# A change to a kernel

A Trainium2 kernel in raw Bass. Each change is traced through the code before it is run; then its result is given, and at the end why.

## The inputs

From the reference program:

~~~python
D_MODEL = 1024
BATCH = 1
SEQ = 256
DEPTH = 2
DEC_BATCH = 8
DEC_SEQ = 8
PAST_LEN = 256
PAGE_SIZE = 128
N_A_LAYERS = DEPTH // 2
N_B_LAYERS = DEPTH - N_A_LAYERS
A_HEADS = 8
A_DV = D_MODEL // A_HEADS
A_DK = A_DV // 2
A_HK = A_HEADS * A_DK
A_HV = A_HEADS * A_DV
A_PROJ = 2 * A_HK + 2 * A_HV + 2 * A_HEADS
MLSTM_CHUNK = 64
B_HEADS = 8
B_HD = D_MODEL // B_HEADS
B_HW = B_HEADS * B_HD
MOBA_BLOCK = 256
MOBA_TOPK = 3
PROMPT_Q_BLOCK = 16
D_FF = 2816
EPS = 1e-6
kernel_name = "yoco_mlstm_moba_macaron_step"
F32 = jnp.float32
_drawn_inputs = setup_inputs
def setup_inputs(seed: int = 0) -> dict:
    key = jax.random.key(seed)
    ks = jax.random.split(key, 24)
    n_pages = PAST_LEN // PAGE_SIZE
    n_pool = (DEC_BATCH * n_pages * 5) // 4
    nrm = jax.random.normal
    x_prompt = nrm(ks[0], (BATCH, SEQ, D_MODEL), F32)
    x_sample = nrm(ks[1], (DEC_BATCH, DEC_SEQ, D_MODEL), F32)
    state_c = 0.1 * nrm(ks[2], (N_A_LAYERS, DEC_BATCH, A_HEADS, A_DK, A_DV), F32)
    state_n = 0.1 * nrm(ks[3], (N_A_LAYERS, DEC_BATCH, A_HEADS, A_DK), F32)
    state_m = 0.5 * nrm(ks[4], (N_A_LAYERS, DEC_BATCH, A_HEADS), F32)
    cache_k = nrm(ks[5], (n_pool, PAGE_SIZE, B_HEADS, B_HD), F32)
    cache_v = nrm(ks[6], (n_pool, PAGE_SIZE, B_HEADS, B_HD), F32)
    page_table = jax.random.permutation(ks[7], n_pool)[:DEC_BATCH * n_pages].reshape(DEC_BATCH, n_pages).astype(jnp.int32)
    g_norm = 1.0 + 0.02 * nrm(ks[8], (DEPTH, 3, D_MODEL), F32)
    w_ffn_in = nrm(ks[9], (DEPTH, 2, D_MODEL, 2 * D_FF), F32) * D_MODEL ** -0.5
    w_ffn_out = nrm(ks[10], (DEPTH, 2, D_FF, D_MODEL), F32) * D_FF ** -0.5
    w_in_a = nrm(ks[11], (N_A_LAYERS, D_MODEL, A_PROJ), F32) * D_MODEL ** -0.5
    b_gate_a = jnp.concatenate([0.1 * nrm(ks[12], (N_A_LAYERS, A_HEADS), F32),
                                3.0 + 0.1 * nrm(ks[13], (N_A_LAYERS, A_HEADS), F32)], axis=-1)
    g_head_a = 1.0 + 0.02 * nrm(ks[14], (N_A_LAYERS, A_HV), F32)
    w_out_a = nrm(ks[15], (N_A_LAYERS, A_HV, D_MODEL), F32) * A_HV ** -0.5
    g_kv = 1.0 + 0.02 * nrm(ks[16], (D_MODEL,), F32)
    w_kv = nrm(ks[17], (D_MODEL, 2 * B_HW), F32) * D_MODEL ** -0.5
    w_q_b = nrm(ks[18], (N_B_LAYERS, D_MODEL, B_HW), F32) * D_MODEL ** -0.5
    w_out_b = nrm(ks[19], (N_B_LAYERS, B_HW, D_MODEL), F32) * B_HW ** -0.5
    g_final = 1.0 + 0.02 * nrm(ks[20], (D_MODEL,), F32)
    return {"x_prompt": x_prompt, "x_sample": x_sample, "state_c": state_c, "state_n": state_n,
            "state_m": state_m, "cache_k": cache_k, "cache_v": cache_v, "page_table": page_table,
            "g_norm": g_norm, "w_ffn_in": w_ffn_in, "w_ffn_out": w_ffn_out, "w_in_a": w_in_a,
            "b_gate_a": b_gate_a, "g_head_a": g_head_a, "w_out_a": w_out_a, "g_kv": g_kv,
            "w_kv": w_kv, "w_q_b": w_q_b, "w_out_b": w_out_b, "g_final": g_final}
def setup_inputs(seed=0):
    import zlib
    import numpy as np
    out = dict(_drawn_inputs(seed))
    spreads = {}
    factors = {'g_head_a': 5.491, 'g_kv': 8.074, 'g_final': 8.649}
    for name, (base, spread) in spreads.items():
        noise = np.random.default_rng([zlib.crc32(name.encode()), seed]).standard_normal(out[name].shape)
        drawn = base * np.exp(spread * noise) if base else spread * noise
        out[name] = __import__('jax').numpy.asarray(drawn.astype(out[name].dtype))
    for name, factor in factors.items():
        out[name] = (out[name] * factor).astype(out[name].dtype)
    return out
~~~

## The kernel

This version passes the check below. Parts that the changes do not touch are left out, as marked.

~~~python
from contextlib import ExitStack
import concourse.bass as bass
from concourse import mybir
D = 1024
KT = D // 128
TP, NB, TS = 256, 8, 8
NS = NB * TS
T = TP + NS
FF = 2816
FK = FF // 128
HALF = FK // 2
H = 8
# ... lines 13 to 15 left out
NPG = PAST // PAGE
# ... lines 17 to 28 left out
P_G, P_HEAD, P_BI, P_BF = 0, 64, 72, 73
P_COLS = 74
N_A0, N_A1, N_A2, N_KV, N_B0, N_B1, N_B2, N_FIN = range(8)
# ... lines 32 to 35 left out
        self.eng, self.sem, self.n = eng, sem, 0
# ... lines 37 to 40 left out
def trunk_program(nc, w_in, w_out, w_a, w_oa, w_kv, w_q, w_ob, w_gate, xp_in, con_in, row_in,
# ... lines 42 to 47 left out
    with ctx:
        def sb(name, shape, dt=f32, where=ctx):
            return where.enter_context(nc.sbuf_tensor(name, shape, dt))
        def sem(name):
            return ctx.enter_context(nc.semaphore(name))
# ... lines 53 to 62 left out
        norm_room = sb("norm_room", [128, 4 * T])
        sq_hi, sq_lo = norm_r[:, 2 * T:3 * T], norm_r[:, 3 * T:4 * T]
        diag = norm_room[:, 2 * T:2 * T + 384]
        root, sqsum = norm_room[:, 0:T], norm_room[:, T:2 * T]
        sq = norm_room[:, 2 * T:4 * T].rearrange("p (s t) -> p s t", s=2)
        work = sb("work", [128, 6 * T])
        with ExitStack() as own:
            hs = sb("hs", [128, KT, 128], f32r, own)
# ... lines 71 to 76 stand in the diff
        v_tok = sb("v_tok", [128, 3, H, DV + 1])
        con = sb("con", [128, C_COLS])
        row_room = sb("row_room", [128, R_COLS])
        row = row_room[0:8, :]
        xp = sb("xp", [128, P_COLS + KT * T])
        par, x = xp[:, 0:P_COLS], xp[:, P_COLS:].rearrange("p (k t) -> p k t", k=KT)
        ones_r = sb("ones_r", [128, 128], f32r)
# ... lines 84 to 88 left out
        with ExitStack() as ov:
            with ExitStack() as own:
# ... lines 91 to 94 left out
                kwm = sb("kwm", [NS, 2, 4, DK], f32, own)
                rows = sb("rows", [128, T + 2 * TS], f32, own)
# ... lines 97 to 133 left out
        rooms = [[page_k[:, 0:1024], page_k[:, 1024:2048]], [keys_room[:, 0:1024], keys_room[:, 1024:2048]],
                      [row_room[:, 0:1024], norm_room[:, 0:1024]]]
        for at in (PAIR, 3 * PAIR):
            rooms.append([split_room[:, at:at + 1024], split_room[:, at + 1024:at + 2048]])
        ident, ones = con[:, C_ID:C_ID + 128], ones_r[:, :].bitcast(f32)
        spread_ident = ident.rearrange("p (a x) -> p a x", a=4)[:, :, 0:2 * TS]
        bank = [ctx.enter_context(nc.psum_tensor(f"bank{i}", [128, 512], f32)) for i in range(8)]
        score_bank = (bank[5], bank[1])
        state_part = [b[:, at:at + DV + 1] for b, at in ((bank[7], 0), (bank[7], 129), (bank[2], 129), (bank[2], 258))]
# ... lines 143 to 176 left out
        sq_done = sem("squares_done")
        sum_done = sem("square_sum_done")
# ... lines 179 to 190 left out
        y_gained = sem("y_chunk_times_gain")
        y_turned = sem("y_tile_transposed")
        y_gained_last = sem("y_last_chunk_tile_times_gain")
        x_last = sem("x_last_chunk_tile_ready")
        sq_last = sem("last_squares_tile_done")
        tok_total = sem("token_totals_done")
        tok_factor = sem("token_factors_of_y_done")
# ... lines 198 to 203 stand in the diff
        gates_mm = sem("gates_multiplied")
        wg_gained = sem("gate_weights_times_gain")
        g_parts = sem("gate_partial_sums_copied")
        g_sum = sem("gate_sums_done")
        f_moved = sem("forget_rows_moved")
        abs_done = sem("gate_abs_done")
        ln_done = sem("gate_log_done")
# ... lines 211 to 280 left out
        at = 0
        U_FFN[0] = at; at += FFN_UNITS
        U_A = at; at += QKV_UNITS + O_UNITS
        U_OA = at; at += 4
        U_FFN[1] = at; at += FFN_UNITS
        U_KV = at; at += 8
        U_FFN[2] = at; at += FFN_UNITS
        U_Q = at; at += 4
        U_OB = at; at += 4
        U_FFN[3] = at; at += FFN_UNITS
        U_END = at
# ... lines 292 to 296 left out
        P_OA = P_A + 4
        P_KV = P_OA + FK
        P_Q = P_KV + 4 + FK
        P_OB = P_Q + 4
        P_FFN = [0, P_OA, P_KV + 4, P_OB]
        HALVES = {1: ((10, 0),), 2: ((10, 1),), 3: ((11, 0),), 4: ((11, 1),), 5: ((12, 0),), 6: ((12, 1),),
                  7: ((13, 0), (13, 1))}
# ... lines 304 to 321 stand in the diff
        def raw_piece(q):
            k, e = PIECES[q]
            return raw[:, 0, 256 * k:256 * e].rearrange("p (c k x) -> p c k x", c=2, k=e - k)
        sq_room = k_all
        block = ctx.enter_context(nc.Block())
        def out_bank(h):
            return bank[7] if h < H - 1 else bank[3]
# ... lines 329 to 346 left out
        def _(sp):
# ... lines 348 to 356 left out
            def ffn(f):
# ... lines 358 to 377 left out
                with sp.Fori(0, (FK - RAW) // RAW) as i:
# ... lines 379 to 400 left out
            def page_of(c, j):
                at = NPG * (c % NB) + j
                page = sp.value_load(pages[0:1, at:at + 1], min_val=0, max_val=kc_in.shape[0] - 1)
# ... lines 404 to 438 left out
            for t in range(3):
                sp.wait_ge(y_even, t + 1)
                sp.wait_ge(y_odd, t + 1)
                if t < 2:
                    sp.dma_start(y_out[128 * t:128 * t + 128, :], raw[:, t, 0:D]).then_inc(s_y, 16)
                else:
                    sp.dma_start(y_out[TP:T, :].rearrange("t (s c) -> (t s) c", s=2), raw[:, t, 0:D // 2]
# ... lines 446 to 451 left out
        def _(pe):
            def passes(out, wh, wl, mh, ml, first, last):
                pe.matmul(out, wh, mh, start=first, stop=False)
                pe.matmul(out, wh, ml, start=False, stop=False)
                return pe.matmul(out, wl, mh, start=False, stop=last)
            def chunk(out, s, c, first=0):
                for kt in range(first, KT):
# ... lines 459 to 464 left out
            def split_at_kt(count):
                return lambda kt: pe.wait_ge(hl_done, count + kt + 1)
# ... lines 467 to 487 left out
            def units(u, p, first, end, **kw0):
                for k in range(first, end):
                    pair_unit(u + k, p + k, u + k, p + k, **(kw0 if k == first else {}))
            def units_to_x(u, p, xbase, first, end, h_wait=None, begun=0):
                for k in range(first, end):
                    pair_unit(u + k, p + k, u + k, p + k, h_wait if k == 0 else None,
                              added=xbase + 2 * k - 2 if k >= 2 else None, last_of_h=(k == end - 1),
                              begun=begun if k == 1 else 0)
            def total(j):
                if j == 0:
                    pe.wait_ge(sum_first, 1)
                    pe.wait_ge(ones_set, 1)
                    pe.matmul(bank[6][:, 0:T], ones, sqsum[:, :], start=True, stop=True).then_inc(ssq_done, 1)
# ... lines 501 to 506 left out
            def first_units():
                pe.wait_ge(warm_set, 1)
                def zeros(count):
                    for _ in range(count):
# ... lines 511 to 536 left out
            def ffn(f, h_wait, between, behind=None, values=0):
# ... lines 538 to 553 left out
                with pe.Fori(0, (FK - 4) // 2) as i:
# ... lines 555 to 557 left out
                def out_chunk(m, m_at, wait_hidden):
                    out = bank[4 + m_at % 2][:, 0:T]
                    if m_at >= 2:
                        pe.wait_ge(x_ready, m + (XB[f] - 1))
                    for part in range(2):
                        pe.wait_ge(lo_done, m * 2 + (u + FK + part + 1))
                        s = (u + FK + part) % 2
                        for kt in range(HALF):
                            g = part * HALF + kt
                            if wait_hidden:
                                pe.wait_ge(hid_lo, FK * f + g + 1)
                            mm = passes(out, w_hi[:, s, kt * 128:kt * 128 + 128],
                                        w_lo[:, s, kt * 128:kt * 128 + 128],
                                        f_hi[:, g, :], f_lo[:, g, :], g == 0, g == FK - 1)
                        mm.then_inc(unit_done, 1)
                if values:
                    pe.wait_ge(v_kept, 4 * values)
# ... lines 575 to 583 stand in the diff
                first, last = kt == 0, kt == KT - 1
                if t < 2:
                    tok = slice(128 * t, 128 * t + 128)
                    pe.matmul(out, h_hi[:, kt, tok], wh, start=first, stop=False)
                    pe.matmul(out, h_lo[:, kt, tok], wh, start=False, stop=False)
                    return pe.matmul(out, h_hi[:, kt, tok], wl, start=False, stop=last)
                pe.matmul(out, hs[:, kt, :], wh, start=first, stop=False)
                return pe.matmul(out, hs[:, kt, :], wl, start=False, stop=last)
# ... lines 592 to 614 left out
            def gates():
# ... lines 616 to 618 left out
                for kt in range(KT):
                    g = 32 * (kt % 4)
                    mm = pe.matmul(bank[7][g:g + 32, 0:T], wg[:, kt, :], x[:, kt, :], start=(kt < 4), stop=(kt >= 4),
                                   tile_position=(0, g), skip_group_check=True)
                mm.then_inc(gates_mm, 1)
            def turn_rows():
                pe.wait_ge(rows_a, 1)
                pe.wait_ge(rows_b, 3)
                for t in range(3):
                    w = 128 if t < 2 else NS
                    pe.transpose(bank[6][0:w, t * 128:t * 128 + 128], rows[:, t * 128:t * 128 + w], ident)
                for a in range(4):
                    at = TP + 2 * TS * a
                    mm = pe.matmul(bank[6][SLOT * a:SLOT * a + SLOT, 384:392], rows[:, at:at + SLOT],
                                   ident[:, 96:104], start=True, stop=True, skip_group_check=True)
# ... lines 634 to 640 left out
            def turn_keys(t):
# ... lines 642 to 645 left out
                w = 128 if t < 2 else NS
                for hp in range(HP):
                    mm = pe.transpose(bank[6 + t % 2][0:w, hp * 128:hp * 128 + 128],
                                      kT[:, hp, t * 128:t * 128 + w], ident)
# ... lines 650 to 668 left out
            def scores_of_two(h):
# ... lines 670 to 677 left out
                for keys, queries, at in ((slice(0, 128), slice(0, 256), 0), (slice(128, 256), slice(128, 256), 256),
                                          (slice(256, 384), slice(256, 320), 384)):
                    w = queries.stop - queries.start
                    for g in range(2):
                        r = slice(64 * g, 64 * g + 64)
                        mm = pe.matmul(score_bank[g][:, at:at + w], kT[r, hp, keys], qT[r, hp, queries],
                                       start=True, stop=True)
                mm.then_inc(head_s, 1)
            def head_outputs(h):
# ... lines 687 to 699 left out
                for a in range(4):
                    pe.matmul(o[SLOT * a:SLOT * a + SLOT, 2 * W:3 * W], qm[:, h % 2, a, :], c0[:, h % 2, a, :],
                              start=True, stop=False, skip_group_check=True)
                for a in range(4):
                    at = 384 + 2 * TS * a
                    mm = pe.matmul(o[SLOT * a:SLOT * a + SLOT, 2 * W:3 * W], pmat[:, at:at + SLOT], v_tok[:, 2, h, :],
                                   start=False, stop=True, skip_group_check=True)
# ... lines 707 to 710 left out
                if h % 2 == 0:
                    for t in range(2):
                        for a in range(4):
                            pe.matmul(bank[2][32 * a:32 * a + 32, 0:DV + 1], kw[:, t, h * 64 + 32 * a:h * 64 + 32 * a + 32],
                                      v_tok[:, t, h + a // 2, :], start=(t == 0), stop=(t == 1),
                                      skip_group_check=True)
# ... lines 717 to 724 left out
            def head_turn(h):
# ... lines 726 to 728 left out
                for t in range(2):
                    pe.transpose(bank[3][:, t * 128:t * 128 + 128], ot[:, t, :], ident)
                pe.matmul(bank[3][:, TP:T], ot[:, 2, :], spread_ident, start=True, stop=True).then_inc(ot_tr, 1)
# ... lines 732 to 800 left out
            def prompt_turn(h):
# ... lines 802 to 806 left out
                for i in range(3):
                    mm = pe.transpose(bank[6][:, i * 128:i * 128 + 128],
                                      pp[:, h % 2, i * 128:i * 128 + 128], ident)
# ... lines 810 to 818 left out
            def new_scores(r):
                for k in range(QB):
                    h, t = QB * (r // 2) + k, TP + SLOT * (r % 2)
                    pe.matmul(bank[r][SLOT * k:SLOT * k + SLOT, PAST:PAST + SLOT], qa[:, h, t:t + SLOT],
                              k_all[:, h, t:t + SLOT], start=True, stop=False, skip_group_check=True)
            def cache_scores(b, groups=(0, 1)):
# ... lines 825 to 830 left out
                for g in groups:
                    out = bank[2 * g + b // 4]
                    if early is not None:
                        for j in range(NPG):
                            for k in range(QB):
                                c = (QB * g + k) * 128
                                mm = pe.matmul(out[SLOT * k:SLOT * k + SLOT, j * PAGE:j * PAGE + PAGE],
                                               q_spread[:, QB * g + k, b // 4, own], rooms[early][j][:, c:c + 128],
                                               start=False, stop=(b % 4 == 3), skip_group_check=True)
                    else:
                        keys = raw[:, raw_of_cache(b) % RAW, :].rearrange("p (j h k) -> p j h k", j=NPG, h=H)
                        for k in range(QB):
                            mm = pe.matmul(out[SLOT * k:SLOT * k + SLOT, 0:PAST], q_spread[:, QB * g + k, b // 4, own],
                                           keys[:, :, QB * g + k, :], start=False, stop=(b % 4 == 3),
                                           skip_group_check=True)
                if groups[-1] == 1:
                    mm.then_inc(kv_used, 1)
            def turn_new_probs(i):
# ... lines 849 to 851 left out
                pe.transpose(bank[r][0:w, 256:384], ss[:, r, PAST + SLOT - w:PAST + SLOT], ident)
            def turn_page_probs(i):
                r = ORDER[i]
                for pg in range(NPG):
                    mm = pe.transpose(bank[r][:, pg * 128:pg * 128 + 128], ss[:, r, pg * PAGE:pg * PAGE + PAGE], ident)
# ... lines 857 to 859 left out
            def new_outputs(q):
                outs = outs_of(q)
                pe.wait_ge(sm_tc, 6 * q + 6)
                for h in range(H):
                    k, r = h % QB, 2 * (h // QB) + q
                    pe.matmul(outs[h // QB][SLOT * k:SLOT * k + SLOT, :],
                              p_new[:, r, SLOT * k:SLOT * k + SLOT], v_tok[:, 2, h, 0:DV],
                              start=(q > 0 or h < QB), stop=False, skip_group_check=True)
            def cache_outputs(b):
# ... lines 869 to 879 left out
                for g in range(2):
                    r = 2 * g + q
                    for pg in range(NPG):
                        for k in range(QB):
                            v = (QB * g + k) * 128
                            mm = pe.matmul(outs[g][SLOT * k:SLOT * k + SLOT, :],
                                           p_spread[:, pg, r, k, own], values[pg][:, v:v + 128],
                                           start=False, stop=(b % 4 == 3 and pg == 1), skip_group_check=True)
# ... lines 888 to 890 left out
            def turn_early_outputs():
                pe.wait_ge(sm_oc, 2)
                for g in range(2):
                    mm = pe.transpose(bank[4][:, g * 128:g * 128 + 128], o_rows[:, 2 * g, :], ident)
                mm.then_inc(sm_ot, 1)
            def turn_late_outputs(g):
# ... lines 897 to 902 left out
                pe.transpose(bank[5 - g][:, 0:128], o_rows[:, 2 * g + 1, :], ident).then_inc(sm_ot, 1)
# ... lines 904 to 966 left out
            turn_late_outputs(0)
            prompt_outputs(7)
            turn_late_outputs(1)
            def attended_at_kt(kt):
                pe.wait_ge(pr_lo, kt + 1)
                pe.wait_ge(sm_lo, kt // 4 + 2)
# ... lines 973 to 1010 stand in the diff
            def split(n, n_at, r_val):
                for part in range(2):
                    split_half(n, n_at, r_val, part)
            def split_half(n, n_at, r_val, part):
                w = width(n_at) // 2
                if part == 0:
# ... lines 1017 to 1019 left out
                sc.activation(w_hi[:, n_at % 2, part * w:part * w + w],
                              raw[:, raw_of(n_at) % RAW, part * w:part * w + w], ACT.Copy).then_inc(hi_done, 1)
# ... lines 1022 to 1029 left out
            def square(j, m):
                c = KT * (j - 1) + m
                if c >= 2:
                    sc.wait_ge(sum_done, c - 1)
                if m < 2:
                    sc.wait_ge(ssq_done, j)
                    if j in (2, 4):
                        sc.wait_ge(rcol_done, j // 2)
                sc.activation(sq[:, m % 2, :], x[:, m, :], ACT.Square).then_inc(sq_done, 1)
            def h_split(m, norm):
# ... lines 1040 to 1047 stand in the diff
                    sc.activation(sq_hi, sqsum, ACT.Copy).then_inc(tot_hi, 1)
                sc.wait_ge(ssq_done, j + 1)
                if j >= 1:
                    sc.wait_ge(rms_done, j)
                sc.activation(root[:, :], bank[6][:, 0:T], ACT.Sqrt, bias=epsc[:, 0:1], scale=1.0 / D
                              ).then_inc(root_done, 1)
            def hidden(f, k, k_at):
# ... lines 1055 to 1060 left out
                sc.activation(dst, up[:, k_at % 2, :], ACT.Copy).then_inc(hid_hi, 1)
            def ffn(f, j_out, norm, post, xbase):
                u = U_FFN[f]
                post()
                with sc.Fori(1 if f == 0 else 0, (FK - 2) // 4) as i:
# ... lines 1066 to 1082 left out
            for q, (a, e) in enumerate(PIECES):
# ... lines 1084 to 1087 left out
                sc.activation(piece(w_hi[:, 0, :], q), raw_piece(q), ACT.Copy
# ... lines 1089 to 1093 left out
            def first_post():
                half = PAIR // 2
                sc.wait_ge(w1_half, 16)
                sc.activation(w_hi[:, 1, 0:half], raw[:, 1, 0:half], ACT.Copy).then_inc(hi_done, 1)
                sc.wait_ge(loaded[1], 16)
                sc.activation(w_hi[:, 1, half:PAIR], raw[:, 1, half:PAIR], ACT.Copy).then_inc(hi_done, 1)
                for i in range(2):
                    sc.activation(sq_room[:, 4 * i:4 * i + 4, :], x[:, 4 * i:4 * i + 4, :], ACT.Square
# ... lines 1102 to 1113 left out
                for i in range(2):
                    sc.activation(sel[32 * i:32 * i + 8, :, :],
                                  ident[0:8, 0:8].unsqueeze(2).to_broadcast([8, H, 128]), ACT.Copy).then_inc(sel_done, 1)
            ffn(0, 1, N_A1, first_post, 0)
            def gather_samples(count):
                sc.wait_ge(hl_done, count)
                for i, part in enumerate((h_hi, h_lo)):
                    sc.activation(hs[:, :, 64 * i:64 * i + 64], part[:, :, TP:T].bitcast(f32), ACT.Copy
                                  ).then_inc(hs_done, 1)
            def keep_prompt_values(i):
                sc.wait_ge(rcol_done, i // 2 + 1)
                for t in range(2):
                    sc.wait_ge(v_mm, 2 * i + t + 1)
                    sc.activation(v_tok[:, t, 4 * (i % 2):4 * (i % 2) + 4, 0:DV],
                                  V_BANKS[i][t].rearrange("p (h d) -> p h d", h=4), ACT.Copy,
                                  scale=rcol[:, t:t + 1]).then_inc(v_kept, 1)
            def lower_sample_values(i):
# ... lines 1131 to 1133 left out
                sc.activation(v_part, V_BANKS[i][2][64:128, :], ACT.Copy, scale=rcol[64:128, 2:3]).then_inc(v_half, 1)
            def tanh(c):
                sc.wait_ge(o_kept, c + 1)
                sc.activation(og[:, c, :], og[:, c, :], ACT.Tanh, scale=0.5).then_inc(tanh_done, 1)
# ... lines 1138 to 1141 left out
            for g in range(1, 4):
                sc.activation(og[0:16, g, :], bank[7][32 * g:32 * g + 16, 0:T], ACT.Copy).then_inc(g_parts, 1)
# ... lines 1144 to 1146 left out
            chain.link(sc.activation(fa[:, :], fa[:, :], ACT.Exp, scale=-1.0))
# ... lines 1148 to 1152 left out
            sc.activation(neg[:, T:384], fa[:, TP:T], ACT.Exp).then_inc(rows_b, 1)
            sc.wait_ge(mt_done, 1)
            sc.activation(rows[96:104, 0:T], mt[:, :], ACT.Exp, scale=-1.0).then_inc(rows_b, 1)
            sc.wait_ge(aw_done, 2)
            sc.activation(rows[32:40, 0:T], g40[0:8, :], ACT.Exp).then_inc(rows_b, 1)
            sc.wait_ge(rows_b, 1)
            sc.activation(neg_hl[0:8, :], neg[:, :], ACT.Copy).then_inc(neg_hi, 1)
# ... lines 1160 to 1167 left out
            sc.activation(cols[:, 0:2, :], bank[6][:, 0:256].rearrange("p (t r) -> p t r", t=2), ACT.Copy
                          ).then_inc(cols_done, 1)
            sc.activation(cols[0:NS, 2, 0:96], bank[6][0:NS, 256:352], ACT.Copy)
            sc.activation(cols[:, 2, 96:104], bank[6][:, 384:392], ACT.Copy).then_inc(cols_done, 1)
            sc.wait_ge(acb_mm, 1)
            sc.activation(acb[:, :, :], bank[7][:, 0:32].rearrange("p (a h) -> p a h", a=4), ACT.Copy
# ... lines 1174 to 1181 left out
            def head_squares(h):
# ... lines 1183 to 1185 left out
                sc.activation(den[:, :].unsqueeze(2),
                              bank[6][:, 0:3 * (DV + 1)].rearrange("p (t d) -> p t d", t=3)[:, :, DV:DV + 1],
                              ACT.Square).then_inc(ssq_h, 1)
                for t in range(3):
                    sc.activation(junk[:, t, :], bank[6][:, t * (DV + 1):t * (DV + 1) + DV], ACT.Square,
                                  accum_out=ssqh[:, t:t + 1]).then_inc(ssq_h, 1)
            def prompt_state(h):
# ... lines 1193 to 1195 left out
                sc.activation(cpn[:, :], bank[2][:, 0:DV + 1], ACT.Copy).then_inc(cp_done, 1)
            def head_scale(h):
# ... lines 1198 to 1200 left out
                for t in range(3):
                    sc.activation(ot[:, t, :], bank[6][:, t * (DV + 1):t * (DV + 1) + DV], ACT.Copy,
                                  scale=scl[:, t:t + 1]).then_inc(ot_done, 1)
            def z_split(h):
                sc.wait_ge(z_done, h + 1)
                sc.wait_ge(half_gain, 1)
                sc.activation(h_hi[:, h, :], og[:, h, :], ACT.Copy, scale=par[:, P_HEAD + h:P_HEAD + h + 1]
# ... lines 1208 to 1241 left out
            def resplit(norm, n, x_last, stage):
                for m in range(KT):
# ... lines 1244 to 1247 left out
                    if m == KT - 2:
                        sc.wait_ge(x_ready, x_last)
# ... lines 1250 to 1289 left out
            def prompt_copy(h):
# ... lines 1291 to 1293 left out
                sc.activation(pt[:, h % 2, :], bank[6][:, 0:384], ACT.Copy).then_inc(pr_tc, 1)
            def prompt_hi(h):
                sc.wait_ge(pr_o, h + 1)
                sc.activation(h_hi[:, h, 0:TP], out_bank(h)[:, 0:TP], ACT.Copy).then_inc(pr_hi, 1)
# ... lines 1298 to 1302 left out
            def sample_rows(r, out):
                sc.activation(o_rows[:, r, :], out, ACT.Copy, scale=sst[:, 2, r:r + 1]
                              ).then_inc(sm_oc, 1)
            def early_hi():
                sc.wait_ge(sm_ot, 1)
                sc.activation(h_hi[:, :, TP:TP + SLOT], bank[4][:, 0:256].rearrange("p (h x) -> p h x", h=H),
                              ACT.Copy).then_inc(sm_hi, 1)
            def late_hi(g):
                sc.wait_ge(sm_ot, g + 2)
                sc.activation(h_hi[:, 4 * g:4 * g + 4, TP + SLOT:T],
                              bank[5 - g][:, 0:128].rearrange("p (h x) -> p h x", h=QB),
                              ACT.Copy).then_inc(sm_hi, 1)
# ... lines 1315 to 1360 left out
                square(5, 7)
                split_at(U_FFN[3] + 1)
                root_of(5)
            ffn(3, 6, None, after_ob, 5 * KT)
            sc.activation(rcol[:, 0:1], epsc[:, :], ACT.Sqrt)
            sc.wait_ge(sum_done, KT * 5 + 7)
            sc.wait_ge(tok_first, 1)
# ... lines 1368 to 1373 stand in the diff
                              ).then_inc(rcol_root, 1)
            def y_upper(t, count):
                sc.wait_ge(tok_factor, count)
# ... lines 1377 to 1383 stand in the diff
            y_upper(1, 2)
            y_upper(2, 2)
        @block.vector
        def _(ve):
            chain = Chain(ve, s_dve)
            def split(n, n_at):
# ... lines 1390 to 1404 left out
            def h_lo_of(m, norm, count):
                ve.wait_ge(hh_done, count)
                ve.scalar_tensor_tensor(out=h_lo[:, m, :], in0=x[:, m, :],
                                        scalar=par[:, P_G + KT * norm + m:P_G + KT * norm + m + 1],
                                        in1=h_hi[:, m, :].bitcast(f32), op0=ALU.mult, op1=ALU.subtract
                                        ).then_inc(hl_done, 1)
            def sum_lo(j):
                ve.wait_ge(tot_hi, j)
                ve.tensor_tensor(sq_lo, sqsum, sq_hi.bitcast(f32), ALU.subtract).then_inc(tot_lo, 1)
# ... lines 1414 to 1417 left out
            def token_factors():
                parts = "p (t c) -> p t c"
                chain.link(ve.tensor_tensor(diag[:, 0:256].rearrange(parts, t=2), rms[:, 0:256].rearrange(parts, t=2),
                                            ident.unsqueeze(1).to_broadcast([128, 2, 128]), ALU.mult))
                chain.link(ve.tensor_tensor(diag[:, 256:384].rearrange(parts, t=2),
                                            rms[:, TP:T].unsqueeze(1).to_broadcast([128, 2, 64]),
                                            ident.rearrange(parts, t=2), ALU.mult))
# ... lines 1425 to 1452 left out
            def ffn(f, norm, hbase, post):
                u, p = U_FFN[f], P_FFN[f]
                post()
                with ve.Fori(1 if f == 0 else 0, (FK - 2) // 4) as i:
# ... lines 1457 to 1483 left out
            def first_post():
# ... lines 1485 to 1493 left out
                ve.tensor_tensor(sqsum[:, :], sq_room[:, 0, :], sq_room[:, 1, :], ALU.add).then_inc(sum_first, 1)
# ... lines 1495 to 1504 left out
                ve.tensor_scalar(par[:, P_HEAD:P_HEAD + H], par[:, P_HEAD:P_HEAD + H], 0.5, None, ALU.mult
                                 ).then_inc(half_gain, 1)
                ve.wait_ge(s_con, 48)
                gain = par[:, P_G + KT * N_A1:P_G + KT * N_A1 + KT]
                ve.tensor_tensor(wg[:, :, :], wg[:, :, :], gain.unsqueeze(2).to_broadcast([128, KT, 32]), ALU.mult
# ... lines 1510 to 1523 left out
            def keep_sample_values(i):
# ... lines 1525 to 1527 left out
                ve.scalar_tensor_tensor(out=v_tok[0:NS, 2, 4 * (i % 2):4 * (i % 2) + 4, 0:DV],
                                        in0=V_BANKS[i][2][0:NS, :].rearrange("p (h d) -> p h d", h=4),
                                        scalar=rcol[0:NS, 2:3], in1=v_part.rearrange("p (h d) -> p h d", h=4),
# ... lines 1531 to 1551 left out
            ve.tensor_scalar(tmp[:, :], g40[0:8, :], par[0:8, P_BI:P_BI + 1], None, ALU.add)
            ve.wait_ge(f_moved, 16)
            chain.link(ve.tensor_scalar(fz[:, :], g40[32:40, :], par[32:40, P_BF:P_BF + 1], None, ALU.add))
# ... lines 1555 to 1573 left out
            ve.tensor_scalar(g40[0:8, 0:TP], tmp[:, 0:TP], cm[:, TP - 1:TP], None, ALU.subtract
                             ).then_inc(aw_done, 1)
            ve.tensor_tensor(g40[0:8, TP:T].rearrange(seqs, b=NB), tmp[:, TP:T].rearrange(seqs, b=NB),
                             cm[:, TP:T].rearrange(seqs, b=NB)[:, :, TS - 1:TS].to_broadcast([8, NB, TS]),
                             ALU.subtract).then_inc(aw_done, 1)
            ve.wait_ge(zero_done, 4)
            ve.tensor_copy(rows[0:8, 0:T], tmp[:, :]).then_inc(rows_a, 1)
            ve.wait_ge(mt_done, 1)
            ve.tensor_copy(mo[:, 0:1], mt[:, TP - 1:TP]).then_inc(mo_done, 1)
            ve.tensor_copy(mo[:, 1:1 + NB].unsqueeze(2), mt[:, TP:T].rearrange(seqs, b=NB)[:, :, TS - 1:TS]
# ... lines 1584 to 1587 left out
            for half in range(2):
                last = neg[:, T:384].rearrange("k (a s t) -> k a s t", a=4, s=2)[:, :, half, TS - 1:TS]
                ve.tensor_tensor(ac_rhs[:, half, :, :], last.to_broadcast([8, 4, H]),
                                 row[:, R_DEL:R_DEL + 8].unsqueeze(1).to_broadcast([8, 4, H]), ALU.mult
# ... lines 1592 to 1597 left out
            def weigh_keys(t):
                w = 128 if t < 2 else NS
                ve.wait_ge(kt_tr, t + 1)
                ve.tensor_tensor(kw[0:w, t, :].rearrange("p (h d) -> p h d", h=H),
                                 bank[6 + t % 2][0:w, :].rearrange("p (h d) -> p h d", h=H),
                                 cols[0:w, t, 32:40].unsqueeze(2).to_broadcast([w, H, DK]), ALU.mult
# ... lines 1604 to 1620 left out
            def spread_queries(h):
                hp, r = h // 2, slice(64 * (h % 2), 64 * (h % 2) + 64)
                for half in range(2):
                    ve.tensor_tensor(
                        qm[64 * half:64 * half + 64, h % 2, :, 8 * half:8 * half + 8],
                        qT[r, hp, TP:T].rearrange("p (a s t) -> p a s t", a=4, s=2)[:, :, half, :],
                        bank[4][r, T:384].rearrange("p (a s t) -> p a s t", a=4, s=2)[:, :, half, :],
                        ALU.mult).then_inc(qm_done, 1)
            def spread_keys(h):
                if h >= 2:
                    ve.wait_ge(head_st, h - 1)
                ve.tensor_tensor(kwm[:, h % 2, :, :],
                                 kw[0:NS, 2, h * DK:h * DK + DK].unsqueeze(1).to_broadcast([NS, 4, DK]),
                                 con[0:NS, C_B4:C_B4 + 4].unsqueeze(2).to_broadcast([NS, 4, DK]), ALU.mult
# ... lines 1635 to 1639 left out
            def variances(h):
                ve.wait_ge(ssq_h, 4 * h + 4)
                chain.link(ve.scalar_tensor_tensor(out=den[:, :].unsqueeze(2), in0=den[:, :].unsqueeze(2), scalar=EPS,
# ... lines 1643 to 1660 left out
            def z_split(h):
                ve.wait_ge(hh_done, 2 * KT + h + 1)
                ve.wait_ge(half_gain, 1)
                ve.scalar_tensor_tensor(out=h_lo[:, h, :], in0=og[:, h, :], scalar=par[:, P_HEAD + h:P_HEAD + h + 1],
# ... lines 1665 to 1767 left out
            def spread_queries_of(q, heads):
                ve.tensor_copy(q_spread[:, heads, q, :].rearrange("p h (s x) -> p h s x", s=4)[:, :, :, 0:TS],
                               qa[:, heads, TP + SLOT * q:TP + SLOT * q + SLOT
# ... lines 1771 to 1799 left out
            def prompt_lo(h):
                ve.wait_ge(pr_hi, h + 1)
                ve.tensor_tensor(h_lo[:, h, 0:TP], out_bank(h)[:, 0:TP], h_hi[:, h, 0:TP].bitcast(f32),
# ... lines 1803 to 1825 left out
            def early_lo():
                ve.wait_ge(sm_hi, 1)
                ve.tensor_tensor(h_lo[:, :, TP:TP + SLOT], bank[4][:, 0:256].rearrange("p (h x) -> p h x", h=H),
                                 h_hi[:, :, TP:TP + SLOT].bitcast(f32), ALU.subtract).then_inc(sm_lo, 1)
            def late_lo(g):
                ve.wait_ge(sm_hi, g + 2)
                ve.tensor_tensor(h_lo[:, 4 * g:4 * g + 4, TP + SLOT:T],
                                 bank[5 - g][:, 0:128].rearrange("p (h x) -> p h x", h=QB),
                                 h_hi[:, 4 * g:4 * g + 4, TP + SLOT:T].bitcast(f32), ALU.subtract).then_inc(sm_lo, 1)
# ... lines 1835 to 1878 left out
                    h_lo_of(m, N_B2, 7 * KT + m + 1)
                split_half(U_FFN[3] + 1, U_FFN[3] + 1, 0, ffn_first)
                sum_lo(5)
                split_half(U_FFN[3] + 1, U_FFN[3] + 1, 1)
                rms_of(5)
            def add_last(a, e):
                m = KT - 1
# ... lines 1886 to 1894 stand in the diff
                ve.wait_ge(rcol_root, count)
                ve.reciprocal(rcol[:, a:e], rcol[:, a:e]).then_inc(tok_factor, 1)
            def y_lower(t, count):
                ve.wait_ge(tok_factor, count)
                ve.wait_ge(y_turned, t + 1)
                ve.tensor_scalar(y_room(t, 0), y_turned_half(t, 0), rcol[:, t:t + 1], None, ALU.mult).then_inc(y_even, 1)
# ... lines 1901 to 1908 stand in the diff
            y_lower(1, 2)
            y_lower(2, 2)
        @block.gpsimd
        def _(gp):
            def add_squares(j, count=KT):
                for m in range(count):
                    c = KT * (j - 1) + m
                    gp.wait_ge(sq_done, c + 1)
                    if m == 0:
                        gp.wait_ge(ssq_done, j)
                        gp.tensor_copy(sqsum[:, :], sq[:, m % 2, :]).then_inc(sum_done, 1)
                    else:
                        gp.wait_ge(sum_done, c)
                        gp.tensor_tensor(sqsum[:, :], sqsum[:, :], sq[:, m % 2, :], ALU.add).then_inc(sum_done, 1)
# ... lines 1923 to 1932 left out
            gp.memset(rows[:, T:T + 2 * TS], 1.0)
            gp.memset(rows[:, 0:T], 0.0).then_inc(zero_done, 1)
# ... lines 1935 to 1958 left out
            gp.dma_start(k_out, k_all[:, :, :]).then_inc(s_out, 16)
            gp.dma_start(v_out, v_tok[:, :, :, 0:DV]).then_inc(s_out, 16)
            add_squares(4)
            gp.wait_ge(unit_done, U_Q)
            gp.memset(q_spread[:, :, :, :], 0.0).then_inc(spread_set, 1)
            gp.memset(p_spread[:, :, :, :, :], 0.0).then_inc(spread_set, 1)
# ... lines 1965 to 1970 stand in the diff
    p = np.arange(128)[:, None]
    con[:, C_ID:C_ID + 128] = np.eye(128)
    s, t = p, np.arange(256)[None, :]
    con[:, C_CAP:C_CAP + 256] = np.where(s <= t, 0.0, -BIG)
    con[:, C_CAP + 256:C_CAP + 384] = np.where(s <= t[:, :128], 0.0, -BIG)
    ts = np.arange(NS)[None, :]
    con[:, C_CAP + 384:C_CAP + 448] = np.where((p < NS) & (p // TS == ts // TS) & (p <= ts), 0.0, -BIG)
# ... lines 1978 to 1983 left out
    con[:, C_SL:C_SL + 2] = np.array(slopes()).reshape(2, QB).T[np.arange(128) // SLOT]
# ... lines 1985 to 1991 left out
    starts[TP::TS] = True
# ... lines 1993 to 1996 left out
def _pair_units(w, first, second):
    import numpy as np
    a = w.reshape(KT, 128, -1)
    out = np.empty((len(first), 128, 2, KT, 128), w.dtype)
    for u, (i, j) in enumerate(zip(first, second)):
        out[u, :, 0] = a[:, :, i:i + 128].transpose(1, 0, 2)
        out[u, :, 1] = a[:, :, j:j + 128].transpose(1, 0, 2)
    return out.reshape(len(first), 128, PAIR)
# ... lines 2005 to 2007 left out
def _value_units(w):
    import numpy as np
    a = w.reshape(2, 4, 128, 2, 512)
    return np.ascontiguousarray(a.transpose(3, 0, 2, 1, 4)).reshape(4, 128, PAIR)
def kernel(**inputs):
# ... lines 2013 to 2017 left out
    w_ffn_in = a["w_ffn_in"].reshape(4, D, 2 * FF)
    w_ffn_out = a["w_ffn_out"].reshape(4, FF, D)
# ... lines 2020 to 2023 left out
    g = w_in_a[:, 2 * HK + 2 * HV:].reshape(KT, 128, 2 * H).transpose(1, 0, 2)
    gate_w[:, :, 0:16] = g
    par = np.zeros((128, P_COLS), np.float32)
    gains = [a["g_norm"][0, 0], a["g_norm"][0, 1], a["g_norm"][0, 2], a["g_kv"],
             a["g_norm"][1, 0], a["g_norm"][1, 1], a["g_norm"][1, 2], a["g_final"]]
    for i, v in enumerate(gains):
        par[:, P_G + KT * i:P_G + KT * i + KT] = v.reshape(KT, 128).T
    par[:, P_HEAD:P_HEAD + H] = a["g_head_a"][0].reshape(H, DV).T
    par[0:8, P_BI] = a["b_gate_a"][0, 0:8]
    par[32:40, P_BF] = a["b_gate_a"][0, 8:16]
    con, row = _constants()
    row[:, R_M0 + TP:R_M0 + T] = np.repeat(a["state_m"][0].T, TS, axis=1)
    xs = np.concatenate([a["x_prompt"].reshape(TP, D), a["x_sample"].reshape(NS, D)])
    c0 = np.empty((H, 2, DK, 4, DV + 1), np.float32)
    c0[..., 0:DV] = a["state_c"][0].reshape(4, 2, H, DK, DV).transpose(2, 1, 3, 0, 4)
    c0[..., DV] = a["state_n"][0].reshape(4, 2, H, DK).transpose(2, 1, 3, 0)
    w_in_units = np.stack([_pair_units(w, [128 * i for i in range(FK)], [FF + 128 * i for i in range(FK)])
                           for w in w_ffn_in])
    first = w_in_units[0, 0].reshape(128, 2, KT, 128)
    w_in_units[0, 0] = np.concatenate([first[:, :, a:e].reshape(128, -1) for a, e in PIECES], axis=1)
    x_rows = xs.reshape(T, KT, 128).transpose(2, 1, 0).reshape(128, KT * T)
    n_pool = a["cache_k"].shape[0]
    arrays = {
        "w_in": w_in_units,
        "w_out": np.ascontiguousarray(w_ffn_out.reshape(4, 2, HALF, 128, KT, 128).transpose(0, 4, 1, 3, 2, 5)
                                      ).reshape(4, 2 * KT, 128, OUTU),
        "w_a": np.concatenate([_pair_units(w_in_a, f, [c + 128 for c in f]) for f in a_first[:1]]
# ... lines 2051 to 2053 left out
        "w_kv": np.concatenate([_plain_units(a["w_kv"][:, 0:H * 128]), _value_units(a["w_kv"][:, H * 128:])]),
# ... lines 2055 to 2057 left out
        "xp_in": np.concatenate([par, x_rows], axis=1),
        "con_in": con, "row_in": row,
        "c0_in": c0.reshape(H, 128, 4, DV + 1),
        "kc_in": np.ascontiguousarray(a["cache_k"].transpose(0, 3, 2, 1)).reshape(n_pool, 128, H * PAGE),
        "vc_in": np.ascontiguousarray(a["cache_v"]).reshape(n_pool, 128, H * 128),
        "pt_in": np.ascontiguousarray(a["page_table"].reshape(1, NB * NPG)),
    }
    outs = {"y_out": (T, D), "k_out": (128, H, T), "v_out": (128, 3, H, DV), "cp_out": (H, DK, DV + 1),
            "cs_out": (H, 128, 4, DV + 1), "m_out": (8, 1 + NB)}
    nc = bacc.Bacc("TRN2", target_bir_lowering=False, num_devices=1)
    args = {n: nc.dram_tensor(n, v.shape, mb.dt.from_np(v.dtype), kind="ExternalInput").ap()
            for n, v in arrays.items()}
    args |= {n: nc.dram_tensor(n, s, mb.dt.float32, kind="ExternalOutput").ap() for n, s in outs.items()}
# ... lines 2071 to 2077 stand in the diff
    cs = r["cs_out"].reshape(H, 2, DK, 4, DV + 1).transpose(3, 1, 0, 2, 4).reshape(1, NB, H, DK, DV + 1)
    out = (y[:TP].reshape(1, TP, D), y[TP:].reshape(NB, TS, D),
           cp[..., 0:DV], cp[..., DV],
           r["m_out"][:, 0].reshape(1, 1, H), k[:TP].reshape(1, TP, H, 128), v[:TP].reshape(1, TP, H, 128),
           cs[..., 0:DV], cs[..., DV], r["m_out"][:, 1:].T.reshape(1, NB, H),
           k[TP:].reshape(NB, TS, H, 128), v[TP:T].reshape(NB, TS, H, 128))
    return tuple(np.ascontiguousarray(o) for o in out)
~~~

## The check

Each version is built for the chip and then run in the instruction-level simulator with its race detector on. The run must end, and the outputs must be finite and agree with the reference within bounds. A version can fail by a data race, a semaphore race, a deadlock, NaN or inf, wrong values, a read of memory that it has not written, or a refusal by the build. The simulator fills memory that was never written with NaN and refuses most reads of bytes that still belong to an earlier tile.

## Change 1, to the kernel above

~~~diff
--- before.py
+++ after.py
@@ -71,6 +71,8 @@
             sel = sb("sel", [128, H, 128], f32r, own)
         keys_room = sb("keys_room", [128, NPG * 1024])
         gate, up, act = (work[:, 2 * T * i:2 * T * i + 2 * T].rearrange("p (s t) -> p s t", s=2) for i in range(3))
+        y_sample = keys_room[:, 0:KT * NS]
+        sample_squares = keys_room[:, KT * NS:KT * NS + 4 * NS].rearrange("p (c x) -> p c x", c=2)
         v_part = work[0:NS, 0:512]
         pp = work[:, 0:768].rearrange("p (s k) -> p s k", s=2)
         pt = work[:, 768:1536].rearrange("p (s k) -> p s k", s=2)
@@ -198,6 +200,7 @@
         y_even = sem("y_part_scaled_by_vector")
         y_odd = sem("y_part_scaled_by_scalar")
         tok_first = sem("first_seven_token_totals")
+        sum_doubled = sem("sample_sum_of_seven_doubled")
         mo_done = sem("last_m_gathered")
         spread_set = sem("spread_zeros_set")
         cp_out_s = sem("prompt_state_stored")
@@ -304,18 +307,19 @@
         XB = [0, 2 * KT, 3 * KT, 5 * KT]
         Y_BANKS = ((0, 1), (2, 3), (7, 4))
         def y_place(t, m):
-            if t < 2:
-                return bank[Y_BANKS[t][m // 4]][:, 128 * (m % 4):128 * (m % 4) + 128]
-            r, c = NS * (m // 4), 128 * (m % 2)
-            return bank[Y_BANKS[t][m // 2 % 2]][r:r + NS, c:c + 128]
+            return bank[Y_BANKS[t][m // 4]][:, 128 * (m % 4):128 * (m % 4) + 128]
         def y_room(t, half):
             w = 512 if t < 2 else 256
             return raw[:, t, w * half:w * half + w]
         def y_turned_half(t, half):
             return bank[Y_BANKS[t][half]][:, 0:512 if t < 2 else 256]
-        def token_parts(at, t):
-            out, rows = bank[6][:, 320 + t:321 + t], norm_room[:, at + 128 * t:at + min(128 * t + 128, T)]
-            return [(out, rows)] if t < 2 else [(out[0:NS], rows), (out[NS:2 * NS], rows)]
+        def token_total_of(last, t):
+            if t == 2:
+                rows = sample_squares[:, last, :]
+            else:
+                at = T + T * last + 128 * t
+                rows = norm_room[:, at:at + 128]
+            return bank[6][:, 320 + t:321 + t], rows
         def piece(t, q):
             k, e = PIECES[q]
             return t.rearrange("p (c k x) -> p c k x", c=2, k=KT)[:, :, k:e, :]
@@ -575,9 +579,12 @@
                     pe.wait_ge(v_sum, 2 * values)
                 out_chunk(0, 0, True)
                 out_chunk(1, 1, False)
-                with pe.Fori(0, (KT - 2) // 2) as i:
+                unrolled = 2 if f == 3 else 0
+                with pe.Fori(0, (KT - 2 - unrolled) // 2) as i:
                     for j in (2, 3):
                         out_chunk(i * 2 + j, j, False)
+                for m in range(KT - unrolled, KT):
+                    out_chunk(m, m, False)
             def value_tile(s, kt, t, out):
                 w = (kt % 4) * 512
                 wh, wl = w_hi[:, s, w:w + 512], w_lo[:, s, w:w + 512]
@@ -973,38 +980,40 @@
             units_to_x(U_OB, P_OB, 4 * KT, 0, 4, attended_at_kt)
             ffn(3, split_at_kt(7 * KT), None, lambda: total(5))
             pe.wait_ge(sum_done, KT * 5 + 7)
+            pe.wait_ge(sum_doubled, 1)
             pe.wait_ge(root_done, 6)
             for t in range(3):
-                for out, squares in token_parts(T, t):
-                    mm = pe.matmul(out, squares, ones[:, 0:1], start=(t == 0), stop=False, skip_group_check=True)
+                out, squares = token_total_of(0, t)
+                mm = pe.matmul(out, squares, ones[:, 0:1], start=(t == 0), stop=False, skip_group_check=True)
             mm.then_inc(tok_first, 1)
             def turn_y(t, first, end):
                 for m in range(first, end):
-                    y = x[:, m, 128 * t:min(128 * t + 128, T)]
-                    if t == 2 and m >= 4:
-                        mm = pe.matmul(y_place(t, m), y, ident, start=True, stop=True, skip_group_check=True)
-                    else:
-                        mm = pe.transpose(y_place(t, m), y, ident)
+                    mm = pe.transpose(y_place(t, m), x[:, m, 128 * t:128 * t + 128], ident)
+                return mm
+            def turn_sample_y(first, end):
+                for m in range(first, end):
+                    mm = pe.transpose(bank[Y_BANKS[2][m // 2]][:, 128 * (m % 2):128 * (m % 2) + 128],
+                                      y_sample[:, 2 * NS * m:2 * NS * m + 2 * NS], ident)
                 return mm
             def token_total(t):
-                for out, squares in token_parts(2 * T, t):
-                    mm = pe.matmul(out, squares, ones[:, 0:1], start=False, stop=True, skip_group_check=True)
+                out, squares = token_total_of(1, t)
+                mm = pe.matmul(out, squares, ones[:, 0:1], start=False, stop=True, skip_group_check=True)
                 return mm
-            pe.wait_ge(y_gained, KT - 1)
+            pe.wait_ge(y_gained, 2 * (KT - 1))
             turn_y(0, 0, 4)
             pe.wait_ge(sq_last, 1)
             token_total(0).then_inc(tok_total, 1)
             turn_y(0, 4, KT - 1)
             pe.wait_ge(y_gained_last, 1)
             turn_y(0, KT - 1, KT).then_inc(y_turned, 1)
-            pe.wait_ge(sq_last, 2)
+            pe.wait_ge(sq_last, 3)
             pe.wait_ge(rcol_root, 1)
             token_total(1)
             token_total(2).then_inc(tok_total, 1)
             turn_y(1, 0, KT - 1)
             pe.wait_ge(y_gained_last, 2)
             turn_y(1, KT - 1, KT).then_inc(y_turned, 1)
-            turn_y(2, 0, KT).then_inc(y_turned, 1)
+            turn_sample_y(0, KT // 2).then_inc(y_turned, 1)
         @block.scalar
         def _(sc):
             chain = Chain(sc, s_act)
@@ -1040,8 +1049,11 @@
                 sc.activation(h_hi[:, m, :], x[:, m, :], ACT.Copy,
                               scale=par[:, P_G + KT * norm + m:P_G + KT * norm + m + 1]).then_inc(hh_done, 1)
             def y_gain(m):
-                sc.activation(x[:, m, :], x[:, m, :], ACT.Copy,
-                              scale=par[:, P_G + KT * N_FIN + m:P_G + KT * N_FIN + m + 1]).then_inc(y_gained, 1)
+                gain = par[:, P_G + KT * N_FIN + m:P_G + KT * N_FIN + m + 1]
+                sc.activation(y_sample[:, NS * m:NS * m + NS], x[:, m, TP:T], ACT.Copy, scale=gain
+                              ).then_inc(y_gained, 1)
+                sc.wait_ge(sq_done, KT * 5 + m + 1)
+                sc.activation(x[:, m, 0:TP], x[:, m, 0:TP], ACT.Copy, scale=gain).then_inc(y_gained, 1)
             def root_of(j):
                 if j >= 1:
                     sc.wait_ge(sum_done, KT * j)
@@ -1368,6 +1380,11 @@
             def last_squares(a, e, count):
                 sc.wait_ge(x_last, count)
                 sc.activation(sq[:, 0, a:e], x[:, KT - 1, a:e], ACT.Square).then_inc(sq_last, 1)
+            def last_sample_squares(count):
+                sc.wait_ge(x_last, count)
+                sc.activation(sample_squares[:, 1, :].rearrange("p (c x) -> p c x", c=2),
+                              x[:, KT - 1, TP:T].unsqueeze(1).to_broadcast([128, 2, NS]), ACT.Square
+                              ).then_inc(sq_last, 1)
             def token_root(count, a, e):
                 sc.wait_ge(tok_total, count)
                 sc.activation(rcol[:, a:e], bank[6][:, 320 + a:320 + e], ACT.Sqrt, bias=epsc[:, 0:1], scale=1.0 / D
@@ -1377,7 +1394,8 @@
                 sc.wait_ge(y_turned, t + 1)
                 sc.activation(y_room(t, 1), y_turned_half(t, 1), ACT.Copy, scale=rcol[:, t:t + 1]).then_inc(y_odd, 1)
             last_squares(0, 128, 1)
-            last_squares(128, T, 2)
+            last_squares(128, TP, 2)
+            last_sample_squares(2)
             token_root(1, 0, 1)
             y_upper(0, 1)
             token_root(2, 1, 3)
@@ -1886,9 +1904,9 @@
                 ve.wait_ge(unit_done, U_FFN[3] + FK + 2 * m + 2)
                 ve.scalar_tensor_tensor(out=x[:, m, a:e], in0=bank[4 + m % 2][:, a:e], scalar=0.5,
                                         in1=x[:, m, a:e], op0=ALU.mult, op1=ALU.add).then_inc(x_last, 1)
-            def last_gain(a, e, count):
+            def last_gain(out, a, e, count):
                 ve.wait_ge(sq_last, count)
-                ve.tensor_scalar(x[:, KT - 1, a:e], x[:, KT - 1, a:e],
+                ve.tensor_scalar(out, x[:, KT - 1, a:e],
                                  par[:, P_G + KT * N_FIN + KT - 1:P_G + KT * N_FIN + KT], None, ALU.mult
                                  ).then_inc(y_gained_last, 1)
             def token_factor(count, a, e):
@@ -1901,8 +1919,9 @@
             ffn(3, None, 0, after_ob)
             add_last(0, 128)
             add_last(128, T)
-            last_gain(0, 128, 1)
-            last_gain(128, T, 2)
+            last_gain(x[:, KT - 1, 0:128], 0, 128, 1)
+            last_gain(x[:, KT - 1, 128:TP], 128, TP, 2)
+            last_gain(y_sample[:, NS * (KT - 1):NS * KT], TP, T, 3)
             token_factor(1, 0, 1)
             y_lower(0, 1)
             token_factor(2, 1, 3)
@@ -1965,6 +1984,9 @@
             gp.memset(p_new[:, :, :], 0.0).then_inc(spread_set, 1)
             add_squares(5)
             add_squares(6, KT - 1)
+            gp.wait_ge(sum_done, KT * 5 + 7)
+            gp.tensor_copy(sample_squares[:, 0, :].rearrange("p (c x) -> p c x", c=2),
+                           sqsum[:, TP:T].unsqueeze(1).to_broadcast([128, 2, NS])).then_inc(sum_doubled, 1)
 def _constants():
     import numpy as np
     con = np.zeros((128, C_COLS), np.float32)
@@ -2071,7 +2093,7 @@
     trunk_program(nc, **args)
     r = run(nc, [arrays], core_ids=[0]).results[0]
     y = r["y_out"]
-    y = np.concatenate([y[:TP], y[TP:].reshape(2, NS, D // 2).transpose(1, 0, 2).reshape(NS, D)])
+    y = np.concatenate([y[:TP], y[TP:].reshape(2, NS, KT // 2, 128).transpose(1, 2, 0, 3).reshape(NS, D)])
     k = r["k_out"].transpose(2, 1, 0)
     v = r["v_out"].transpose(1, 0, 2, 3).reshape(3 * 128, H, DV)
     cp = r["cp_out"].reshape(1, 1, H, DK, DV + 1)
~~~

### Trace

1. Hunks in order.
- `y_sample` is columns 0:512 of `keys_room`. `sample_squares` is columns 512:768, viewed as [128, 2, 128].
- `sum_doubled` is a new semaphore.
- `y_place` keeps only t < 2. `token_total_of` replaces `token_parts`.
- PE `ffn`: for f == 3 the last two output chunks leave the Fori.
- PE tail: a new wait on `sum_doubled`, `y_gained` awaited at 14, `sq_last` awaited at 3, and the new `turn_sample_y` into banks 7 and 4.
- ScalarE: `y_gain` becomes two activations with a `sq_done` wait between them; `last_sample_squares` is new and `last_squares(128, TP, 2)` is narrower.
- VectorE: `last_gain` takes an output and is called three times.
- GpSimd: a doubling copy after `add_squares(6, KT - 1)`.
- Host: a new reorder of the sample rows of y.

2. Space and views. `keys_room` has 2 * 1024 = 2048 columns and the new views end at 768, so nothing is allocated. Who else holds those bytes? The printed user is `rooms[1]`, page data read by PE in the attention. The new writers act in the tail of `ffn(3, ...)`, whose x chunks depend on PE work issued after the attention. Some of the page loads are in lines left out; the printed lines show no later use.

3. PE loop for f == 3. `(KT - 2 - 2) // 2` = 2 trips. Trip 0 does m = 2, 3; trip 1 does m = 4, 5; then `range(6, 8)` does 6 and 7. Banks are `4 + m_at % 2`: 4, 5, 4, 5, 4, 5. The waits use m, so chunk 6 waits `x_ready` at 6 + 39 = 45, exactly as in the old loop. For other f, `range(8, 8)` is empty. The sequence of matmuls and increments is unchanged.

4. Token totals. With last = 0 and t = 1, `at` = T + 128, inside `sqsum` (T to 2T). With last = 1, `at` = 2T + 128, inside `sq[:, 0, :]`. For t = 2 the stationary operand is [128, 128] and the output is `bank[6][:, 322:323]`, all 128 partitions. The t = 0 matmul has start set and clears all four quadrants of bank 6; t = 1 and 2 then overwrite, since their bits are clear, and the second round adds. Tokens 0..63 stand twice, on rows 0..63 and 64..127. The values are right.

5. `sum_doubled`. GpSimd waits `sum_done` at 47. Its last add is c = 46, which brings it to 47, so the wait can be met. It copies SBUF to SBUF, [128, 2, 64] on both sides, which touches no PSUM. PE waits `sum_doubled` at 1 before reading `sample_squares[:, 0, :]`. That is ordered.

6. `y_gain(m)`. Could its new wait block for ever? `square(6, m)` gives `sq_done` = 40 + m + 1 on the same engine. The old gain overwrote x in place, so the square had to stand ahead of it for right values; the call sites are left out. The first activation writes only `y_sample[:, 64m:64m+64]`; the second rewrites `x[:, m, 0:TP]` after the square has completed. Seven chunks give 14 increments, and PE waits `2 * (KT - 1)` = 14. Chunks 0..6 are covered in both x and `y_sample`.

7. `sq_last`. ScalarE emits 1 after columns 0:128, 2 after 128:256 and 3 after `last_sample_squares(2)`. Both of the latter need `x_last` at 2, which `add_last(128, T)` supplies. PE waits `sq_last` at 3 before `token_total(1)` and `token_total(2)`, so both inputs have landed.

8. `y_gained_last`. VectorE now raises it three times:
- 1 by `last_gain(x[:, KT - 1, 0:128], 0, 128, 1)`;
- 2 by `last_gain(x[:, KT - 1, 128:TP], 128, TP, 2)`;
- 3 by `last_gain(y_sample[:, NS * (KT - 1):NS * KT], TP, T, 3)`, which writes columns 448:512.
Which PE wait covers the third? PE has `pe.wait_ge(y_gained_last, 1)` before `turn_y(0, KT - 1, KT)` and `pe.wait_ge(y_gained_last, 2)` before `turn_y(1, KT - 1, KT)`. Straight after comes `turn_sample_y(0, KT // 2)`. There is no wait at 3.

9. The trips of `turn_sample_y`: m = 0 reads 0:128 into bank 7; m = 1 reads 128:256; m = 2 reads 256:384 into bank 4; m = 3 reads `y_sample[:, 384:512]`. The last includes 448:512, chunk 7 of the samples, which the third gain writes. Does another wait order them indirectly? `sq_last` at 3 only shows that ScalarE squared x; the third gain itself starts on that same value. `rcol_root` at 1 comes from a ScalarE root for tile 0. `y_gained` at 14 comes from ScalarE's chunks 0..6. PE has no later wait, so nothing carries VectorE's third completion to PE. In the old code the second gain covered 128:T, samples included, so a count of 2 was enough; the split took the samples out of it.

10. Timing may well favour the writer: PE does seven transposes of tile 1 and then more between `sq_last` at 3 and trip m = 3. That is elapsed time, not an order, and the race detector asks for an order. If PE did get there first it would read old page data in 448:512.

11. Remaining places. Bank 4 was last read for chunk 6, whose update precedes `sum_done` at 47, so its reuse is ordered. Transposes with K = 128 and M = 128 fit the 256 columns that `y_turned_half(2, half)` reads. Partition 64c + s holds chunk 2·pair + c of token s. The host reshape (2, 64, 4, 128) with transpose (1, 2, 0, 3) restores s, pair, c, d. The third gain only reads `x[:, KT - 1, TP:T]`, alongside squares already finished by its wait at 3.

12. Weighing. Shapes, banks and layout hold, and no wait asks for an unreachable count. The fault is the missing order between VectorE's write of `y_sample[:, 448:512]` and PE's transpose at m = 3. The pair is unordered on every schedule, whichever side happens to be faster. The forecast is a data race in SBUF, reported at the sample transposes at the end of the kernel.

Verdict before the run: it fails with a data race (chance of passing: 4 in 100).

### Result

The version failed with a data race.

~~~text
RaceCondition: Single-core race (core 0)
READ(keys_room) without proper synchronization with prior op WRITE(keys_room) which is DVE instruction #1123, but this READ is only synchronized with DVE instructions through #1122.
Prior Instruction I-9433 : DVE TensorScalarPtr wait:S[last_squares_tile_done]>=3 out=[dt.float32@keys_room_set+448:[[2048, 128], [1, 64]]] in=[dt.float32@xp_set+2570:[[2634, 128], [1, 64]], dt.float32@xp_set+63:[[2634, 128], [1, 1]]] op0=AluOpType.mult reverse0=False op1=AluOpType.bypass reverse1=False apply_transpose=False is_tensor_scalar_addr=False is_scalar_tensor_tensor=False is_tensor_tensor_scan=False negate_second_output=False  update:S[y_last_chunk_tile_times_gain]++1
Current Instruction I-6089 :  PE Matmult out=[dt.float32@bank4_set+128:[[512, 128], [1, 128]]] in=[dt.float32@con_set:[[1268, 128], [1, 128]], dt.float32@keys_room_set+384:[[2048, 128], [1, 128]]] start_tensor_calc=True stop_tensor_calc=True is_transpose=True tile_size=(128, 128) tile_position=(0, 0)  update:S[y_tile_transposed]++1
~~~

## Trying a fix

Steps 8 and 9 found this fault. The write at `keys_room_set+448` is VectorE's third `last_gain`, instruction #1123; the read of 128 columns from +384 is trip m = 3 of `turn_sample_y`, synchronized only through #1122, the second gain. The repair is a PE wait for `y_gained_last` at 3.

~~~diff
--- before.py
+++ after.py
@@ -1014,5 +1014,7 @@
             pe.wait_ge(y_gained_last, 2)
             turn_y(1, KT - 1, KT).then_inc(y_turned, 1)
-            turn_sample_y(0, KT // 2).then_inc(y_turned, 1)
+            turn_sample_y(0, KT // 2 - 1)
+            pe.wait_ge(y_gained_last, 3)
+            turn_sample_y(KT // 2 - 1, KT // 2).then_inc(y_turned, 1)
         @block.scalar
         def _(sc):
~~~

Three calls of `last_gain` raise `y_gained_last` to 3, so the new wait can be met; the third waits only for `sq_last` at 3, which needs nothing from the sample transposes. Only m = 3 reads columns 448:512, so the wait stands before it. The remaining risk is a second fault behind the first, such as a left-out user of `keys_room` or a left-out `y_gain` call placed before its square. Chance of passing: 88 in 100.

The patched version passed the check.

The pass confirms that a PE wait for `y_gained_last` at 3 closes the race and that no second fault stood behind it in this check; the patched version was not run on a chip. The patch cures the fault. It keeps the whole change and holds back only trip m = 3, the trip that needs the third gain, so trips 0 to 2 can still overlap that gain. The printed code shows no other place to mend.

## Why change 1 failed

A read on one engine is ordered after another engine's write only by a wait, direct or through a chain of waits, for a count that cannot be reached before the write has completed. The Trainium skill's architecture overview has the engines run in parallel and synchronise only through semaphores. Before the change, `last_gain(128, T, 2)` included the samples, so count 2 sufficed. A chip is exposed too: had PE arrived first, it would have transposed stale bytes into chunk 7; not run.

The trace in hindsight. The forecast was right. Steps 8 and 9 decided it, and both hold. The old page data of step 10 is a guess, since other uses of `keys_room` may stand in left-out lines. Step 2 rests on left-out page loads and step 6 on left-out call sites of `y_gain`. The patched version's pass in the simulator settles the doubts of steps 2 and 6, and bears out what steps 5 and 11 say of `sum_doubled`, bank 4 and the host reorder, for this check only.

To carry over. When a change splits one producer instruction into several that raise the same semaphore, recount every consumer's wait against the increment that now covers the bytes it reads, above all where one slice moves to a new buffer.
